# A change to a kernel

A Trainium2 kernel in Tile for eight cores. Each change is traced through the code before it is run; then its result is given, and at the end why.

## The inputs

From the reference program:

~~~python
D_MODEL = 1024
BATCH = 1
SEQ = 2048
DEPTH = 1
N_META = 16
SWA_HEADS = 8
SWA_KV_HEADS = 2
SWA_HEAD_DIM = 64
SWA_WIDTH = SWA_HEADS * SWA_HEAD_DIM
SWA_KV_WIDTH = SWA_KV_HEADS * SWA_HEAD_DIM
WINDOW = 128
GLA_HEADS = 4
GLA_WIDTH = D_MODEL - SWA_WIDTH
GLA_V_DIM = GLA_WIDTH // GLA_HEADS
GLA_K_DIM = GLA_V_DIM // 2
GLA_K_WIDTH = GLA_HEADS * GLA_K_DIM
GLA_GATE_RANK = 16
GLA_TAU = 16.0
GLA_CHUNK = 64
D_FF = ((8 * D_MODEL + 3 * 256 - 1) // (3 * 256)) * 256
LN_EPS = 1e-5
RMS_EPS = 1e-6
ALPHA = (2.0 * DEPTH) ** 0.25
BETA = (8.0 * DEPTH) ** -0.25
IN_SPLITS = (SWA_WIDTH, SWA_KV_WIDTH, SWA_KV_WIDTH,
             GLA_K_WIDTH, GLA_K_WIDTH, GLA_WIDTH,
             GLA_WIDTH, GLA_GATE_RANK)
D_IN = int(sum(IN_SPLITS))
NEG_INF = -1e30
kernel_name = "hymba_gla_swa_sink_alibi_deepnorm"
_drawn_inputs = setup_float32
def setup_float32(seed: int = 0) -> dict:
    key = jax.random.key(0)
    ks = jax.random.split(key, 20)
    f32 = jnp.float32
    nrm = lambda k, shape, s: jax.random.normal(k, shape, dtype=f32) * s
    col_scale = np.ones((D_IN,), dtype=np.float32)
    off = np.concatenate([[0], np.cumsum(IN_SPLITS)])
    col_scale[off[2]:off[3]] = BETA
    col_scale[off[5]:off[6]] = BETA
    return {
        "x": nrm(ks[0], (BATCH, SEQ, D_MODEL), 1.0),
        "meta_tokens": nrm(ks[1], (N_META, D_MODEL), 1.0),
        "ln_in_g": 1.0 + nrm(ks[2], (D_MODEL,), 0.02),
        "ln_in_b": nrm(ks[3], (D_MODEL,), 0.02),
        "w_in": nrm(ks[4], (DEPTH, D_MODEL, D_IN), D_MODEL ** -0.5) * jnp.asarray(col_scale),
        "b_in": nrm(ks[5], (DEPTH, D_IN), 0.02),
        "w_gate_lr2": nrm(ks[6], (DEPTH, GLA_GATE_RANK, GLA_K_WIDTH), GLA_GATE_RANK ** -0.5),
        "b_gate_lr2": nrm(ks[7], (DEPTH, GLA_K_WIDTH), 0.1),
        "attn_sinks": nrm(ks[8], (DEPTH, SWA_HEADS), 0.5),
        "gla_norm_g": 1.0 + nrm(ks[9], (DEPTH, GLA_V_DIM), 0.02),
        "w_out": nrm(ks[10], (DEPTH, D_MODEL, D_MODEL), BETA * D_MODEL ** -0.5),
        "ln1_g": 1.0 + nrm(ks[11], (DEPTH, D_MODEL), 0.02),
        "ln1_b": nrm(ks[12], (DEPTH, D_MODEL), 0.02),
        "w_ffn_gate": nrm(ks[13], (DEPTH, D_MODEL, D_FF), D_MODEL ** -0.5),
        "w_ffn_up": nrm(ks[14], (DEPTH, D_MODEL, D_FF), D_MODEL ** -0.5),
        "w_ffn_down": nrm(ks[15], (DEPTH, D_FF, D_MODEL), BETA * D_FF ** -0.5),
        "ln2_g": 1.0 + nrm(ks[16], (DEPTH, D_MODEL), 0.02),
        "ln2_b": nrm(ks[17], (DEPTH, D_MODEL), 0.02),
    }
def setup_float32(seed=0):
    import zlib
    import numpy as np
    out = dict(_drawn_inputs(seed))
    spreads = {}
    factors = {'meta_tokens': 3.889,
     'b_in': 4.463,
     'b_gate_lr2': 5.816,
     'attn_sinks': 8.0,
     'gla_norm_g': 8.0,
     'ln1_g': 2.723,
     'ln1_b': 2.767,
     'ln2_g': 2.86,
     'ln2_b': 2.874}
    for name, (base, spread) in spreads.items():
        noise = np.random.default_rng([zlib.crc32(name.encode()), seed]).standard_normal(out[name].shape)
        drawn = base * np.exp(spread * noise) if base else spread * noise
        out[name] = __import__('jax').numpy.asarray(drawn.astype(out[name].dtype))
    for name, factor in factors.items():
        out[name] = (out[name] * factor).astype(out[name].dtype)
    return out
def setup_inputs():
    return {k: jnp.asarray(v).astype(jnp.bfloat16) for k, v in setup_float32(0).items()}
~~~

## The kernel

This version passes the check below. Parts that the changes do not touch are left out, as marked.

~~~python
import numpy as np
import concourse.bass as bass
import concourse.tile as tile
from concourse import mybir
from concourse.libnrt import PhysicalAddress, get_dma_mask_from_physical, logical_to_physical_core_id
FP32 = mybir.dt.float32
BF16 = mybir.dt.bfloat16
AF = mybir.ActivationFunctionType
ALU = mybir.AluOpType
AX = mybir.AxisListType
ALPHA = 2.0 ** 0.25
LN_EPS = 1e-5
RMS_EPS = 1e-6
TAU = 16.0
# ... lines 15 to 17 left out
def kernel(tc, ins, outs):
# ... lines 19 to 21 left out
    b_in = ins["b_in"]
# ... lines 23 to 30 left out
    with ExitStack() as st:
        const = st.enter_context(tc.sbuf_pool(name="const", bufs=1))
        wts = st.enter_context(tc.sbuf_pool(name="wts", bufs=1))
        ps = st.enter_context(tc.psum_pool(name="ps", bufs=1))
        SPLIT = 5
        aT0 = const.tile([128, SPLIT, 256], BF16, name="aT0")
        aTs = [aT0[:, f] for f in range(SPLIT)]
        sgp = st.enter_context(tc.sbuf_pool(name="sgp", bufs=3))
        ET = mybir.EngineType
        h1T = const.tile([128, 8, 256], BF16, name="h1T")
        mix = st.enter_context(ExitStack())
# ... lines 42 to 50 stand in the diff
        every = act.tile([128, 8, 260], BF16, name="every")
        ccs = ExitStack()
        cc1 = ccs.enter_context(tc.collective(replica_groups=GROUPS, shared_outs=[every[:]], sems=1))
        warm = const.tile([128, 1], FP32, name="warm")
        nc.vector.memset(warm[:], 0.0)
        wz = const.tile([128, 512], BF16, name="wz")
        nc.vector.memset(wz[:], 0.0)
        vra = const.tile([34, 128], BF16, name="vra")
        vrb = const.tile([32, 128], BF16, name="vrb")
        nc.vector.memset(vrb[:], 0.0)
        hT = act.tile([128, 8, 402], BF16, name="hT")
# ... lines 62 to 67 stand in the diff
        pid = nc.sync.partition_id()
        xo = act.tile([128, 2, 1024], BF16, name="xo")
        xm = act.tile([16, 1024], BF16, name="xm")
        xh = act.tile([128, 1024], BF16, name="xh")
        own_off = pid * 256
        halo_off = (pid * 256 + 1920) % 2048
        nc.sync.dma_start(out=xo[:, 0, :], in_=x[0, bass.ds(own_off, 128), :])
        nc.sync.dma_start(out=xo[:, 1, :], in_=x[0, bass.ds(own_off + 128, 128), :])
# ... lines 76 to 97 stand in the diff
        def load_wi(a, b):
            nc.sync.dma_start(out=wi[:, :, a:b], in_=w_in_v[:, :, a:b])
        load_wi(0, 256)
# ... lines 101 to 103 left out
        bb = const.tile([128, 1152], BF16, name="bb")
        nc.sync.dma_start(out=bb[:, 0:128], in_=b_in[0:1, 640:768].to_broadcast([128, 128]))
        load_wi(256, 512)
        load_wi(1280, 1792)
        nc.sync.dma_start(out=bb[:, 128:1152], in_=b_in[0:1, 1280:2304].to_broadcast([128, 1024]))
# ... lines 109 to 113 left out
        wgu = []
# ... lines 115 to 120 left out
        def gu_tile(name="wgu"):
            return wts.tile([128, 2, 8, 256], BF16, name=name, tag="wgu", bufs=4)
# ... lines 123 to 131 left out
        ident = const.tile([128, 128], BF16, name="ident")
# ... lines 133 to 135 left out
        dist = const.tile([128, 2, 274], FP32, name="dist")
        prev_c = ((0, 128), (18, 146))
        cur_c = ((146, 274), (146, 274))
        meta_o = (128, 0)
        for blk in range(2):
# ... lines 141 to 150 left out
            m0 = meta_o[blk]
# ... lines 152 to 154 left out
        bias = const.tile([128, 2, 8, 274], FP32, name="bias")
        def bias_mul(h, eng):
            if eng == 0:
                nc.vector.tensor_scalar(out=bias[:, :, h, :], in0=dist[:], scalar1=-(2.0 ** -(h + 1)), scalar2=None, op0=ALU.mult)
            else:
                nc.scalar.mul(out=bias[:, :, h, :], in_=dist[:], mul=-(2.0 ** -(h + 1)))
# ... lines 161 to 163 left out
        V_LG, V_LB, V_Q, V_K, V_VS, V_QG, V_KG, V_VG, V_1G, V_1B, V_BG, V_GN, V_GL = 0, 8, 16, 20, 21, 22, 24, 26, 34, 42, 50, 52, 53
        vca = const.tile([128, 34], FP32, name="vca")
        vcb = const.tile([128, 20], FP32, name="vcb")
        def col(i, p0=0, p1=128, n=1):
            return vca[p0:p1, i:i + n] if i < 34 else vcb[p0:p1, i - 34:i - 34 + n]
        def pow_rs(rs, n=1):
            nc.gpsimd.tensor_tensor(out=rs, in0=rs, in1=neghalf[0:rs.shape[0], 0:n], op=ALU.pow)
        def ln_stats_dve(srcs, p, eps):
            stt = wk.tile([128, 2, 6], FP32, name="stt", tag="stt", bufs=4)
            for jj in range(2):
                nc.vector.bn_stats(out=stt[0:p, jj, :], in_=srcs[jj])
            mv = wk.tile([128, 2], FP32, name="mv", tag="mv", bufs=4)
            nc.vector.bn_aggr(out=mv[0:p, :], in_=stt[0:p].rearrange("p a b -> p (a b)"))
            rs = wk.tile([128, 1], FP32, name="rs", tag="rs", bufs=4)
            nc.vector.tensor_scalar(out=rs[0:p], in0=mv[0:p, 1:2], scalar1=eps, scalar2=None, op0=ALU.add)
            pow_rs(rs[0:p])
            return mv, rs
# ... lines 181 to 194 stand in the diff
        def ln_apply(src, p, mv, rs):
            nc.vector.tensor_scalar(out=src, in0=src, scalar1=mv[0:p, 0:1], scalar2=rs[0:p, :],
                                    op0=ALU.subtract, op1=ALU.mult)
        def evac_affine(eng, out_ap, in_ap, g_ap, b_ap):
            if eng == 0:
                nc.vector.tensor_scalar(out=out_ap, in0=in_ap, scalar1=g_ap, scalar2=b_ap,
                                        op0=ALU.mult, op1=ALU.add)
            else:
                ACTF(out=out_ap, in_=in_ap, func=AF.Identity, bias=b_ap, scale=g_ap)
        xs = [xo[:, t, :] for t in range(2)]
# ... lines 205 to 239 stand in the diff
        def own(tt):
            return slice(146 + tt * 128, 146 + (tt + 1) * 128)
        vce = const.tile([128, 6], FP32, name="vce")
        nc.vector.tensor_scalar(out=vce[:], in0=vca[:, 16:22], scalar1=0.125, scalar2=None, op0=ALU.mult)
        vcg = const.tile([128, 2], FP32, name="vcg")
        nc.vector.tensor_scalar(out=vcg[:], in0=vca[:, V_QG:V_QG + 2], scalar1=0.125, scalar2=None, op0=ALU.mult)
        qT = act.tile([128, 4, 256], BF16, name="qT")
        def q_proj(t, eng):
            p = projT(t * 128, 146, 402)
            if eng == 0:
                nc.vector.tensor_scalar(out=qT[:, t, :], in0=p[:, 0:256], scalar1=col(V_Q + t), scalar2=0.125,
                                        op0=ALU.add, op1=ALU.mult)
# ... lines 252 to 285 stand in the diff
        kT = act.tile([128, 2, 402], BF16, name="kT")
        p = projT(512, 0, 402)
        for g in range(2):
            gs, ot = slice(g * 64, (g + 1) * 64), slice((1 - g) * 64, (2 - g) * 64)
            ACTF(out=kT[gs, g, :], in_=p[gs, 0:402], func=AF.Identity, bias=col(V_K, g * 64, (g + 1) * 64))
            nc.vector.memset(kT[gs, g, 144:146], 0.0)
            nc.vector.tensor_copy(out=kT[ot, g, :], in_=kT[gs, g, :])
        cs = act.tile([128, 2, 274], FP32, name="cs")
        for ct in range(2):
            p = mm_ps()
            nc.tensor.matmul(p[:, 0:274], lhsT=wg2[:, ct * 128:(ct + 1) * 128], rhs=glT[:], start=True, stop=True)
            sp = wk.tile([128, 274], FP32, name="sp", tag="sp")
            ACTF(out=sp[:], in_=p[:, 0:274], func=AF.Softplus, scale=-1.0, bias=nbg[:, ct:ct + 1])
# ... lines 299 to 306 stand in the diff
                nc.tensor.matmul(p[:, i * 128:(i + 1) * 128], lhsT=hT[:, k, c0:c0 + 128], rhs=wi[:, k, 640:768],
                                 start=(k == 0), stop=(k == 7))
        nc.vector.tensor_tensor(out=vs[:, :, :, 0:64], in0=p[:, 0:384].rearrange("p (i g d) -> p i g d", i=3, g=2),
                                in1=bb[:, 0:128].rearrange("p (g d) -> p g d", g=2).unsqueeze(1).to_broadcast([128, 3, 2, 64]), op=ALU.add)
        btot = act.tile([128, 2, 2], FP32, name="btot")
        b128 = act.tile([128, 2, 2], FP32, name="b128")
        for par in range(2):
# ... lines 314 to 319 stand in the diff
            kc = (0, 128)[blk]
            jq, par, g = h // 2, h % 2, h // 4
            sp_ = mm_ps("sc")
            nc.tensor.matmul(sp_[:, 0:274], lhsT=qT[par * 64:(par + 1) * 64, jq, blk * 128:(blk + 1) * 128],
                             rhs=kT[par * 64:(par + 1) * 64, g, kc:kc + 274], start=True, stop=True)
            s_ = wk.tile([128, 274], FP32, name="s", tag="s", bufs=3)
            nm = wk.tile([128, 1], FP32, name="nm", tag="nm", bufs=4)
            nc.vector.tensor_tensor_reduce(out=s_[:], in0=sp_[:, 0:274], in1=bias[:, blk, h, :], scale=-1.0, scalar=3e38,
                                           op0=ALU.add, op1=ALU.min, accum_out=nm[:])
            ACTF(out=pts[blk][:, :, h], in_=s_[:], func=AF.Exp, scale=-1.0, bias=nm[:])
        def scores(blk, g):
            for h in range(4 * g, 4 * g + 4):
                score(blk, h)
        at = {}
        def at_m(blk):
            m0 = meta_o[blk]
            tpm = tp_ps("tpm")
            nc.tensor.transpose(tpm[:, 0:128], pts[blk][:, m0:m0 + 16, :].rearrange("p k h -> p (k h)"), ident[:])
            ptm = wk.tile([128, 128], BF16, name="ptm", tag="ptm")
            ACTF(out=ptm[:], in_=tpm[:, 0:128], func=AF.Copy)
            at[blk, "m"] = ptm
            at[blk, "o"] = wk.tile([128, 512], BF16, name="osb", tag="osb")
        def chunks(blk):
            return (((0, 128), 0), ((146, 274), 1)) if blk == 0 else (((18, 146), 1), ((146, 274), 2))
        def at_t(blk, g):
            P = pts[blk]
            tpa = tp_ps("tpa")
            for ci, ((c0, c1), _) in enumerate(chunks(blk)):
# ... lines 348 to 355 stand in the diff
            o_ps = mm_ps("o_ps")
            for t in range(4):
                for ci in range(2):
                    nc.tensor.matmul(o_ps[:, t * 65:(t + 1) * 65], lhsT=pta[:, ci, t * 128:(t + 1) * 128],
                                     rhs=vs[:, chunks(blk)[ci][1], g, :], start=(t == 0 and ci == 0), stop=False, skip_group_check=True)
# ... lines 361 to 363 left out
            den = wk.tile([128, 4, 1], FP32, name="den", tag="den")
            nc.vector.tensor_tensor(out=den[:], in0=ov[:, :, 64:65], in1=P[:, m0 + 16, g * 4:(g + 1) * 4].unsqueeze(2), op=ALU.add)
            nc.vector.reciprocal(out=den[:], in_=den[:])
            nc.vector.tensor_tensor(out=osb[:, g * 256:(g + 1) * 256].rearrange("p (t d) -> p t d", t=4), in0=ov[:, :, 0:64],
                                    in1=den[:].to_broadcast([128, 4, 64]), op=ALU.mult)
        def at_o(blk):
            osb = at[blk, "o"]
            tpo = tp_ps("tpo")
            for t in range(4):
                nc.tensor.transpose(tpo[:, t * 128:(t + 1) * 128], osb[:, t * 128:(t + 1) * 128], ident[:])
            ACTF(out=oT[:, 0:4, blk * 128:(blk + 1) * 128], in_=tpo[:, 0:512].rearrange("p (t q) -> p t q", t=4),
                 func=AF.Copy, scale=1.0 / ALPHA)
# ... lines 376 to 378 left out
        for ct in range(2):
            e = wk.tile([128, 274], BF16, name="es", tag="es")
            ACTF(out=e[:, 18:274], in_=cs[:, ct, 18:274], func=AF.Exp, scale=1.0 / TAU, bias=btot[:, ct, 0:1])
            ACTF(out=e[:, 0:16], in_=cs[:, ct, 0:16], func=AF.Exp, scale=1.0 / TAU, bias=btot[:, ct, 1:2])
# ... lines 383 to 394 stand in the diff
            p = projT(1024 + ct * 128, 128, 402)
            if ct == 0:
                ACTF(out=kgT[:, ct, :], in_=p[:, 0:274], func=AF.Identity, bias=col(V_KG + ct))
            else:
                nc.vector.tensor_scalar(out=kgT[:, ct, :], in0=p[:, 0:274], scalar1=col(V_KG + ct), scalar2=None, op0=ALU.add)
        for ct in range(2):
# ... lines 401 to 422 stand in the diff
            p = mm_ps()
            for k in range(8):
                nc.tensor.matmul(p[:], lhsT=hT[:, k, own(tt)], rhs=wi[:, k, 1280:1792], start=(k == 0), stop=(k == 7))
            nc.vector.tensor_tensor(out=vg[:, tt, :], in0=p[:], in1=bb[:, 128:640], op=ALU.add)
        kst = act.tile([128, 2, 256], BF16, name="kst")
        kstm = act.tile([16, 256], BF16, name="kstm")
        tp = tp_ps("tp_ks")
        for tt in range(2):
            for ct in range(2):
                nc.tensor.transpose(tp[:, tt * 256 + ct * 128: tt * 256 + (ct + 1) * 128],
                                    ks[:, ct, 18 + tt * 128:18 + (tt + 1) * 128], ident[:])
        for ct in range(2):
            nc.tensor.transpose(tp[0:16, 512 + ct * 128:512 + (ct + 1) * 128], ks[:, ct, 0:16], ident[:])
        nc.vector.tensor_copy(out=kst[:].rearrange("p a b -> p (a b)"), in_=tp[:, 0:512])
        nc.scalar.copy(out=kstm[:], in_=tp[0:16, 512:768])
# ... lines 438 to 449 left out
        for ct in range(2):
# ... lines 451 to 461 left out
        tp = tp_ps("tp_vm")
# ... lines 463 to 465 left out
        nc.scalar.copy(out=vgm[:], in_=tp[0:16, 0:512])
# ... lines 467 to 478 left out
        rg = act.tile([128, 2, 512], BF16, name="rg")
        def rg_proj(tt):
# ... lines 481 to 483 left out
            nc.vector.tensor_tensor(out=rg[:, tt, :], in0=p[:], in1=bb[:, 640:1152], op=ALU.add)
        at_m(0)
        at_t(0, 0)
        qg_proj(0, 1)
        at_t(0, 1)
        qg_proj(1, 0)
        sm_ps = mm_ps("sm_ps")
        for ct in range(2):
            for hh in range(2):
                h = 2 * ct + hh
                nc.tensor.matmul(sm_ps[hh * 64:(hh + 1) * 64, ct * 128:(ct + 1) * 128],
                                 lhsT=kstm[:, ct * 128 + hh * 64:ct * 128 + (hh + 1) * 64],
                                 rhs=vgm[:, h * 128:(h + 1) * 128], start=True, stop=True)
# ... lines 497 to 503 stand in the diff
        qm = act.tile([128, 2, 256], BF16, name="qm")
        km = act.tile([128, 2, 256], BF16, name="km")
        x1 = act.tile([128, 2, 256], BF16, name="x1")
        x2 = act.tile([128, 2, 256], BF16, name="x2")
        def decays(ct):
            b = cs[:, ct, 18:274]
            kk = kgT[:, ct, 18:274]
            dm, d1 = dms[ct]
            dmf = dm[:].rearrange("p c t -> p (c t)")
            e1 = wk.tile([128, 256], BF16, name="e1", tag="e1")
            ACTF(out=e1[:], in_=dmf, func=AF.Exp, scale=-1.0 / TAU)
            nc.vector.tensor_tensor(out=qm[:, ct, :], in0=qgT[:, ct, :], in1=e1[:], op=ALU.mult)
# ... lines 516 to 522 left out
            for par, src in ((0, kk), (1, qgT[:, ct, :])):
                v = lambda a: a.rearrange("p (h c t) -> p h c t", h=2, c=2)[:, :, par, :]
                nc.vector.tensor_tensor(out=v(x1[:, ct, :]), in0=v(src), in1=v(e3[:]), op=ALU.mult)
            e4 = wk.tile([128, 256], BF16, name="e4", tag="e4")
            for par in range(2):
                sl = slice(par * 128, (par + 1) * 128)
                ACTF(out=e4[:, sl], in_=b[:, sl], func=AF.Exp, scale=(1 - 2 * par) / TAU, bias=b128[:, ct, par:par + 1])
            nc.vector.tensor_tensor(out=x2[:, ct, 0:128], in0=kk[:, 0:128], in1=e4[:, 0:128], op=ALU.mult)
            nc.vector.tensor_tensor(out=x2[:, ct, 128:256], in0=qgT[:, ct, 128:256], in1=e4[:, 128:256], op=ALU.mult)
            e = wk.tile([128, 256], BF16, name="ei", tag="ei")
            ACTF(out=e[:], in_=b, func=AF.Exp, scale=-1.0 / TAU)
            nc.gpsimd.tensor_tensor(out=qi[:, ct, :], in0=qgT[:, ct, :], in1=e[:], op=ALU.mult)
        causal = const.tile([128, 128], FP32, name="causal")
# ... lines 536 to 550 stand in the diff
            hs = slice(hh * 64, (hh + 1) * 64)
            p = mm_ps()
            pv = p[:].rearrange("p (tt ct i) -> p tt ct i", tt=2, ct=2)
# ... lines 554 to 559 left out
            a = ad[hh]
            pf = p[:].rearrange("p (s i) -> p s i", s=4)
            af = a[:].rearrange("p tt ct i -> p (tt ct) i")
            nc.vector.tensor_tensor(out=af[0:64], in0=pf[0:64], in1=causal[0:64, :].unsqueeze(1).to_broadcast([64, 4, 128]), op=ALU.mult)
            nc.vector.tensor_tensor(out=af[64:128, :, 64:128], in0=pf[64:128, :, 64:128],
                                    in1=causal[64:128, 64:128].unsqueeze(1).to_broadcast([64, 4, 64]), op=ALU.mult)
        def cross(hh):
            hs = slice(hh * 64, (hh + 1) * 64)
# ... lines 568 to 570 left out
            a = act.tile([128, 2, 128], BF16, name=f"a2{hh}")
            nc.scalar.copy(out=a[:].rearrange("p c i -> p (c i)"), in_=p[:, 0:256])
            a2.append(a)
        for hh in range(2):
# ... lines 575 to 582 stand in the diff
        for ct in range(2):
            nc.vector.tensor_tensor(out=bm[:, ct, :], in0=every[:, :, 256 + ct], in1=every[:, :, 258 + ct], op=ALU.add)
            nc.vector.tensor_tensor(out=bm[:, ct, :], in0=bm[:, ct, :], in1=tab[:, 2:10], op=ALU.mult)
            pc = wk.tile([128, 8], FP32, name="pc", tag="pc")
# ... lines 587 to 593 stand in the diff
        dgs = {}
        for ct in range(2):
            for r in (0, 1, 2, 3, 4, 5, 6, 8):
                dg = wk.tile([128, 128], BF16, name="dg", tag="dg", bufs=6)
# ... lines 598 to 605 stand in the diff
        ops = {}
        def op_a(tt):
            pp = ops[tt] = [mm_ps("op") for _ in range(2)]
            for half in range(2):
                for j in range(4):
                    nc.tensor.matmul(pp[half][:, j * 128:(j + 1) * 128], lhsT=hT[:, half * 4 + j, own(tt)],
                                     rhs=ident[:], start=(j == 0), stop=False, skip_group_check=True)
            op_k(tt, range(4))
        def op_k(tt, kr):
            for k in kr:
                for half in range(2):
                    nc.tensor.matmul(ops[tt][half][:], lhsT=oT[:, k, tt * 128:(tt + 1) * 128], rhs=wo[:, k, half * 512:(half + 1) * 512],
                                     start=False, stop=(k == 7), skip_group_check=True)
        ogs = {}
        def og_mm(tt):
            o_ps = ogs[tt] = mm_ps("og_ps")
            for ct in range(2):
                for hh in range(2):
                    h = 2 * ct + hh
                    oh = o_ps[:, h * 128:(h + 1) * 128]
                    nc.tensor.matmul(oh, lhsT=ad[hh][:, tt, ct, :], rhs=vg[:, tt, h * 128:(h + 1) * 128],
                                     start=(h == 0), stop=False, skip_group_check=True)
                    if tt == 1:
                        nc.tensor.matmul(oh, lhsT=a2[hh][:, ct, :], rhs=vg[:, 0, h * 128:(h + 1) * 128],
                                         start=False, stop=False, skip_group_check=True)
            for ct in range(2):
                nc.tensor.matmul(o_ps[:, ct * 256:(ct + 1) * 256], lhsT=qi[:, ct, tt * 128:(tt + 1) * 128],
                                 rhs=sbd[:, ct].rearrange("p h d -> p (h d)"), start=False, stop=True, skip_group_check=True)
        def og_norm(tt):
            o_ps = ogs[tt]
            p0f = pts[0][:].rearrange("p k h -> p (k h)")
            sq = p0f[:, 1024:2048].bitcast(FP32).rearrange("p (h d) -> p h d", h=4)
            ACTF(out=sq.rearrange("p h d -> p (h d)"), in_=o_ps[:], func=AF.Square, scale=128.0 ** -0.5)
# ... lines 639 to 645 stand in the diff
                nc.vector.scalar_tensor_tensor(out=og[:, hs], in0=o_ps[:, hs], scalar=rs4[:, h:h + 1], in1=sr[:, tt, hs],
                                               op0=ALU.mult, op1=ALU.mult)
            ogs[tt] = og
        def og_t(tt):
            og = ogs[tt]
            tp = tp_ps("tp_og")
            for h in range(4):
                nc.tensor.transpose(tp[:, h * 128:(h + 1) * 128], og[:, h * 128:(h + 1) * 128], ident[:])
            nc.vector.tensor_scalar(out=oT[:, 4:8, tt * 128:(tt + 1) * 128], in0=tp[:, 0:512].rearrange("p (h q) -> p h q", h=4),
                                    scalar1=col(V_GN), scalar2=1.0 / ALPHA, op0=ALU.mult, op1=ALU.mult)
# ... lines 656 to 662 stand in the diff
            nc.vector.tensor_scalar(out=xn[:, 0:512], in0=pp[0][:], scalar1=mv[:, 0:1], scalar2=rs[:],
                                    op0=ALU.subtract, op1=ALU.mult)
# ... lines 665 to 675 stand in the diff
            n = c1 - c0
# ... lines 677 to 708 stand in the diff
        man.close()
        mix.close()
        act = st.enter_context(tc.sbuf_pool(name="ffn", bufs=1, reuse_waits="tile"))
        wk = st.enter_context(tc.sbuf_pool(name="wkf", bufs=2, reuse_waits="tile"))
        w_dn = ins["w_ffn_down"][0].rearrange("(k p) c -> p k c", p=128)
# ... lines 714 to 724 left out
        with tc.collective(replica_groups=GROUPS, shared_outs=[evs[:]], sems=3) as cc:
            piece = 0
            for tt in range(2):
                cuts = (0, 512, 1024) if tt == 0 else (0, 512, 768, 1024)
                pp = [mm_ps("dn") for _ in cuts[1:]]
# ... lines 730 to 740 left out
                stt = wk.tile([128, 4, 6], FP32, name="st4", tag="st4")
# ... lines 742 to 744 left out
                mv = wk.tile([128, 2], FP32, name="mv", tag="mv")
                nc.vector.bn_aggr(out=mv[:], in_=stt[:].rearrange("p a b -> p (a b)"))
                rs = wk.tile([128, 1], FP32, name="rs", tag="rs")
# ... lines 748 to 781 left out
~~~

## The check

Each version is built for the chip and then run in the instruction-level simulator with its race detector on. The run must end, and the outputs must be finite and agree with the reference within bounds. A version can fail by a data race, a semaphore race, a deadlock, NaN or inf, wrong values, a read of memory that it has not written, or a refusal by the build. The simulator fills memory that was never written with NaN and refuses most reads of bytes that still belong to an earlier tile. Tile gives a tile its slot at its first write; tiles of one tag take their slots in the order in which the code first writes them, while other ready work may be reordered; a deadlock over slots is found when the kernel is built.

## Change 1, to the kernel above

~~~diff
--- before.py
+++ after.py
@@ -42,9 +42,9 @@
         act = mix.enter_context(tc.sbuf_pool(name="act", bufs=1))
         wk = mix.enter_context(tc.sbuf_pool(name="wk", bufs=2))
         def mm_ps(name="mm"):
-            return ps.tile([128, 512], FP32, name=name, tag="mm", bufs=5)
+            return ps.tile([128, 512], FP32, name=name, tag="mm", bufs=6)
         def tp_ps(name="tp"):
-            return ps.tile([128, 1024], BF16, name=name, tag="tp", bufs=3)
+            return ps.tile([128, 1024], BF16, name=name, tag="tp", bufs=2)
         ACTF = nc.scalar.activation
         man = ExitStack()
         man.enter_context(tc.manual_schedule(engines={ET.PE, ET.Activation, ET.DVE, ET.Pool}))
@@ -62,6 +62,13 @@
         nc.vector.memset(hT[:, :, 144:146], 0.0)
         neghalf = const.tile([128, 4], FP32, name="neghalf")
         nc.vector.memset(neghalf[:], -0.5)
+        vs = act.tile([128, 3, 2, 65], BF16, name="vs")
+        nc.vector.memset(vs[:], 1.0)
+        ad = [act.tile([128, 2, 2, 128], BF16, name=f"ad{hh}") for hh in range(2)]
+        for hh in range(2):
+            nc.vector.memset(ad[hh][64:128, :, :, 0:64], 0.0)
+        sbd = act.tile([128, 2, 2, 128], BF16, name="sbd")
+        nc.vector.memset(sbd[:], 0.0)
         nsl = const.tile([128, 8], FP32, name="nsl")
         for h in range(8):
             nc.vector.memset(nsl[:, h:h + 1], -(2.0 ** -(h + 1)))
@@ -76,22 +83,13 @@
         nc.sync.dma_start(out=xh[:], in_=x[0, bass.ds(halo_off, 128), :])
         tab = const.tile([128, 16], FP32, name="tab")
         nc.sync.dma_start(out=tab[:], in_=table_d[bass.ds(pid, 1), :].to_broadcast([128, 16]))
-        def rows(t, r0, n, src):
-            nc.scalar.dma_start(out=t[r0:r0 + n, :], in_=src.rearrange("(a p) -> a p", p=128))
+        def rows(t, r0, n, src, eng=None):
+            (eng or nc.scalar).dma_start(out=t[r0:r0 + n, :], in_=src.rearrange("(a p) -> a p", p=128))
         nc.scalar.dma_start(out=xm[:], in_=ins["meta_tokens"][:, :])
         rows(vra, 0, 8, ins["ln_in_g"][:])
         rows(vra, 8, 8, ins["ln_in_b"][:])
         rows(vra, 16, 18, b_in[0, 0:2304])
         ACTF(out=warm[:], in_=warm[:], func=AF.Softplus)
-        nc.scalar.dma_start(out=vrb[19:20, 0:16], in_=b_in[0:1, 2304:2320])
-        wg2 = const.tile([16, 256], BF16, name="wg2")
-        nc.scalar.dma_start(out=wg2[:], in_=ins["w_gate_lr2"][0])
-        rows(vrb, 16, 2, ins["b_gate_lr2"][0, :])
-        sk = const.tile([128, 8], BF16, name="sk")
-        nc.scalar.dma_start(out=sk[:], in_=ins["attn_sinks"][0:1, :].to_broadcast([128, 8]))
-        rows(vrb, 18, 1, ins["gla_norm_g"][0, :])
-        rows(vrb, 0, 8, ins["ln1_g"][0, :])
-        rows(vrb, 8, 8, ins["ln1_b"][0, :])
         w_in = ins["w_in"]
         wi = wts.tile([128, 8, 2320], BF16, name="wi", tag="wi")
         w_in_v = w_in[0].rearrange("(k p) e -> p k e", p=128)
@@ -181,14 +179,14 @@
         pts = [act.tile([128, 274, 8], BF16, name=f"pt{b}") for b in range(2)]
         junk_v = pts[1][:].rearrange("p k h -> p (k h)")[:, 0:1024]
         def sums_act(src, p):
-            mv = wk.tile([128, 2], FP32, name="mva", tag="mva")
+            mv = wk.tile([128, 2], FP32, name="mva", tag="mva", bufs=3)
             ACTF(out=junk_v[0:p], in_=src, func=AF.Identity, scale=1.0 / 1024, accum_out=mv[0:p, 0:1])
             ACTF(out=junk_v[0:p], in_=src, func=AF.Square, scale=1.0 / 32, accum_out=mv[0:p, 1:2])
             return mv
         def sums_fin(mv, p, eps):
-            sq = wk.tile([128, 1], FP32, name="sq", tag="sq")
+            sq = wk.tile([128, 1], FP32, name="sq", tag="sq", bufs=3)
             nc.vector.tensor_tensor(out=sq[0:p], in0=mv[0:p, 0:1], in1=mv[0:p, 0:1], op=ALU.mult)
-            rs = wk.tile([128, 1], FP32, name="rsa", tag="rsa")
+            rs = wk.tile([128, 1], FP32, name="rsa", tag="rsa", bufs=3)
             nc.vector.scalar_tensor_tensor(out=rs[0:p], in0=mv[0:p, 1:2], scalar=eps, in1=sq[0:p], op0=ALU.add, op1=ALU.subtract)
             pow_rs(rs[0:p])
             return rs
@@ -205,35 +203,46 @@
         mask8 = const.tile([128, 8], FP32, name="mask8")
         nc.vector.tensor_reduce(out=mask8[:], in_=ident[:].rearrange("p (k h) -> p h k", h=8), axis=AX.X, op=ALU.add)
         mv_m = sums_act(xm[:], 16)
-        for h in (0, 1, 2):
-            bias_mul(h, 0)
-        for h in (3, 4):
-            bias_mul(h, 1)
+        bias_mul(3, 1)
+        ln0 = ln_stats_dve([xs[0][:, 0:512], xs[0][:, 512:1024]], 128, LN_EPS)
+        mv_1 = sums_act(xs[1], 128)
+        mv_h = sums_act(xh[:], 128)
+        bias_mul(4, 1)
         rs_m = sums_fin(mv_m, 16, LN_EPS)
-        ln0 = ln_stats_dve([xs[0][:, 0:512], xs[0][:, 512:1024]], 128, LN_EPS)
-        vca_ps = tp_ps("vca_ps")
-        nc.tensor.transpose(vca_ps[:, 0:34], vra[:], ident[0:34, 0:34])
-        mv_1 = sums_act(xs[1], 128)
-        nc.vector.tensor_copy(out=vca[:], in_=vca_ps[:, 0:34])
+        bias_mul(0, 0)
         rs_1 = sums_fin(mv_1, 128, LN_EPS)
         ln_apply(xs[0], 128, *ln0)
+        vca_ps = ps.tile([128, 1024], BF16, name="vca_ps", tag="mm", bufs=6)
+        nc.tensor.transpose(vca_ps[:, 0:34], vra[:], ident[0:34, 0:34])
+        nc.vector.tensor_copy(out=vca[:], in_=vca_ps[:, 0:34])
         tpo_ = [tp_ps("tp_own").rearrange("p (k c) -> p k c", k=4) for _ in range(2)]
         def tpose_own(t):
             for k in range(8):
                 nc.tensor.transpose(tpo_[k // 4][:, k % 4, t * 128:(t + 1) * 128], xs[t][:, k * 128:(k + 1) * 128], ident[:])
         tpose_own(0)
+        rs_h = sums_fin(mv_h, 128, LN_EPS)
         ln_apply(xs[1], 128, mv_1, rs_1)
         tpose_own(1)
-        lnh = ln_stats_dve([xh[:, 0:512], xh[:, 512:1024]], 128, LN_EPS)
-        for k in range(8):
-            evac_affine(k % 2, hT[:, k, 146:402], tpo_[k // 4][:, k % 4, :], col(V_LG + k), col(V_LB + k))
-            if k == 3:
-                ln_apply(xm[:], 16, mv_m, rs_m)
-        ln_apply(xh[:], 128, *lnh)
+        ln_apply(xm[:], 16, mv_m, rs_m)
+        ln_apply(xh[:], 128, mv_h, rs_h)
+        KO = (0, 4, 1, 5, 2, 6, 3, 7)
+        for k in KO:
+            evac_affine(k // 4, hT[:, k, 146:402], tpo_[k // 4][:, k % 4, :], col(V_LG + k), col(V_LB + k))
+        wg2 = const.tile([16, 256], BF16, name="wg2")
+        sk = const.tile([128, 8], BF16, name="sk")
+        nc.gpsimd.dma_start(out=vrb[19:20, 0:16], in_=b_in[0:1, 2304:2320])
+        nc.gpsimd.dma_start(out=wg2[:], in_=ins["w_gate_lr2"][0])
+        rows(vrb, 16, 2, ins["b_gate_lr2"][0, :], nc.gpsimd)
+        rows(vrb, 18, 1, ins["gla_norm_g"][0, :], nc.gpsimd)
+        rows(vrb, 0, 8, ins["ln1_g"][0, :], nc.gpsimd)
+        rows(vrb, 8, 8, ins["ln1_b"][0, :], nc.gpsimd)
+        nc.gpsimd.dma_start(out=sk[:], in_=ins["attn_sinks"][0:1, :].to_broadcast([128, 8]))
+        bias_mul(1, 0)
+        bias_mul(2, 0)
         def projT(cols, r0, r1, m=128):
             p = mm_ps()
             n = r1 - r0
-            for k in range(8):
+            for k in KO:
                 nc.tensor.matmul(p[0:m, 0:n], lhsT=wi[:, k, cols:cols + m], rhs=hT[:, k, r0:r1],
                                  start=(k == 0), stop=(k == 7))
             return p
@@ -252,34 +261,34 @@
             else:
                 ACTF(out=qT[:, t, :], in_=p[:, 0:256], func=AF.Identity, scale=0.125, bias=vce[:, t:t + 1])
         q_proj(0, 1)
+        q_proj(1, 0)
         tpx = [tp_ps("tp_aux").rearrange("p (k c) -> p k c", k=4) for _ in range(2)]
         for k in range(8):
             nc.tensor.transpose(tpx[k // 4][:, k % 4, 128:144], xm[:, k * 128:(k + 1) * 128], ident[0:16, 0:16])
         for k in range(8):
             nc.tensor.transpose(tpx[k // 4][:, k % 4, 0:128], xh[:, k * 128:(k + 1) * 128], ident[:])
-        for k in range(8):
-            evac_affine(k % 2, hT[:, k, 0:144], tpx[k // 4][:, k % 4, 0:144], col(V_LG + k), col(V_LB + k))
-        q_proj(1, 0)
+        for k in KO:
+            evac_affine(k // 4, hT[:, k, 0:144], tpx[k // 4][:, k % 4, 0:144], col(V_LG + k), col(V_LB + k))
         vcb_ps = tp_ps("vcb_ps")
         nc.tensor.transpose(vcb_ps[:, 0:32], vrb[:], ident[0:32, 0:32])
         nc.vector.tensor_copy(out=vcb[:], in_=vcb_ps[:, 0:20])
         nbg = act.tile([128, 2], FP32, name="nbg")
         nc.vector.tensor_scalar(out=nbg[:], in0=col(V_BG, n=2), scalar1=-1.0, scalar2=None, op0=ALU.mult)
-        for blk in range(2):
-            m0 = meta_o[blk]
-            nc.gpsimd.tensor_copy(out=bias[:, blk, 0:5, m0 + 16:m0 + 17], in_=sk[:, 0:5].unsqueeze(2))
         nslp = const.tile([128, 8], FP32, name="nslp")
         nc.gpsimd.tensor_scalar(out=nslp[:], in0=nsl[:], scalar1=tab[:, 0:1], scalar2=None, op0=ALU.mult)
         halo_m = const.tile([128, 1], FP32, name="halo_m")
         nc.gpsimd.tensor_scalar(out=halo_m[:], in0=tab[:, 1:2], scalar1=-1.0, scalar2=None, op0=ALU.mult)
         def bias_fix(h0, h1):
-            nc.gpsimd.tensor_scalar(out=bias[:, 0, h0:h1, 0:128], in0=bias[:, 0, h0:h1, 0:128],
+            nc.vector.tensor_scalar(out=bias[:, 0, h0:h1, 0:128], in0=bias[:, 0, h0:h1, 0:128],
                                     scalar1=halo_m[:], scalar2=None, op0=ALU.add)
             for blk in range(2):
                 m0 = meta_o[blk]
                 nc.gpsimd.tensor_tensor(out=bias[:, blk, h0:h1, m0:m0 + 16], in0=bias[:, blk, h0:h1, m0:m0 + 16],
                                         in1=nslp[:, h0:h1].unsqueeze(2).to_broadcast([128, h1 - h0, 16]), op=ALU.add)
+                nc.gpsimd.tensor_copy(out=bias[:, blk, h0:h1, m0 + 16:m0 + 17], in_=sk[:, h0:h1].unsqueeze(2))
         bias_fix(0, 4)
+        for h in (5, 6, 7):
+            nc.gpsimd.tensor_scalar(out=bias[:, :, h, :], in0=dist[:], scalar1=-(2.0 ** -(h + 1)), scalar2=None, op0=ALU.mult)
         p = projT(2304, 128, 402, m=16)
         glT = act.tile([16, 274], BF16, name="glT")
         nc.vector.tensor_scalar(out=glT[:], in0=p[0:16, 0:274], scalar1=col(V_GL, 0, 16), scalar2=None, op0=ALU.add)
@@ -299,8 +308,6 @@
             for a, b in ((18, 274), (0, 16)):
                 nc.vector.tensor_tensor_scan(out=cs[:, ct, a:b], data0=sp[:, a:b], data1=sp[:, a:b], initial=0.0,
                                              op0=ALU.add, op1=ALU.bypass)
-        vs = act.tile([128, 3, 2, 65], BF16, name="vs")
-        nc.gpsimd.memset(vs[:], 1.0)
         p = mm_ps()
         for i, c0 in enumerate((0, 146, 274)):
             for k in range(8):
@@ -314,6 +321,20 @@
             nc.vector.tensor_scalar(out=b128[:, :, par:par + 1], in0=cs[:, :, 145:146], scalar1=(2 * par - 1) / TAU, scalar2=None, op0=ALU.mult)
         nc.vector.tensor_scalar(out=btot[:, :, 0:1], in0=cs[:, :, 273:274], scalar1=-1.0 / TAU, scalar2=None, op0=ALU.mult)
         nc.vector.tensor_scalar(out=btot[:, :, 1:2], in0=cs[:, :, 15:16], scalar1=-1.0 / TAU, scalar2=None, op0=ALU.mult)
+        dms = []
+        for ct in range(2):
+            b = cs[:, ct, 18:274]
+            bc = b.rearrange("p (c t) -> p c t", c=4)
+            rf = wk.tile([128, 4, 1], FP32, name="rf", tag="rf")
+            nc.gpsimd.tensor_tensor(out=rf[:], in0=bc[:, :, 0:1], in1=bc[:, :, 63:64], op=ALU.add)
+            nc.gpsimd.tensor_scalar(out=rf[:], in0=rf[:], scalar1=0.5, scalar2=None, op0=ALU.mult)
+            dm = wk.tile([128, 4, 64], FP32, name="dm", tag="dm")
+            nc.gpsimd.tensor_tensor(out=dm[:], in0=bc, in1=rf[:].to_broadcast([128, 4, 64]), op=ALU.subtract)
+            nc.gpsimd.tensor_scalar(out=dm[:], in0=dm[:], scalar1=85.0 * TAU, scalar2=-85.0 * TAU, op0=ALU.min, op1=ALU.max)
+            d1 = wk.tile([128, 2, 2, 64], FP32, name="d1", tag="d1")
+            nc.gpsimd.tensor_tensor(out=d1[:], in0=b.rearrange("p (h c t) -> p h c t", h=2, c=2),
+                                    in1=bc[:, 0:4:2, 63:64].unsqueeze(3).to_broadcast([128, 2, 2, 64]), op=ALU.subtract)
+            dms.append((dm, d1))
         oT = act.tile([128, 8, 256], BF16, name="oT")
         vbd = act.tile([128, 8, 65], BF16, name="vbd")
         def score(blk, h):
@@ -348,8 +369,10 @@
                 for t in range(4):
                     nc.tensor.transpose(tpa[:, ci * 512 + t * 128:ci * 512 + (t + 1) * 128], P[:, c0:c1, g * 4 + t], ident[:])
             pta = wk.tile([128, 2, 512], BF16, name="pta", tag="pta", bufs=2)
-            nc.vector.tensor_copy(out=pta[:, 0], in_=tpa[:, 0:512])
-            nc.scalar.copy(out=pta[:, 1], in_=tpa[:, 512:1024])
+            if g == 0:
+                nc.vector.tensor_copy(out=pta[:].rearrange("p a b -> p (a b)"), in_=tpa[:])
+            else:
+                nc.scalar.copy(out=pta[:].rearrange("p a b -> p (a b)"), in_=tpa[:])
             at[blk, g] = pta
         def at_v(blk, g):
             pta, ptm, osb, P, m0 = at[blk, g], at[blk, "m"], at[blk, "o"], pts[blk], meta_o[blk]
@@ -383,12 +406,6 @@
             es.append(e)
         nc.gpsimd.tensor_copy(out=snd[:, 256:258].unsqueeze(2), in_=btot[:, :, 0:1])
         nc.gpsimd.tensor_tensor(out=snd[:, 258:260].unsqueeze(2), in0=btot[:, :, 0:1], in1=snd[:, 256:258].unsqueeze(2), op=ALU.subtract)
-        for h in (5, 6, 7):
-            nc.gpsimd.tensor_scalar(out=bias[:, :, h, :], in0=dist[:], scalar1=-(2.0 ** -(h + 1)), scalar2=None, op0=ALU.mult)
-        for blk in range(2):
-            m0 = meta_o[blk]
-            nc.gpsimd.tensor_copy(out=bias[:, blk, 5:8, m0 + 16:m0 + 17], in_=sk[:, 5:8].unsqueeze(2))
-        bias_fix(4, 8)
         scores(0, 0)
         kgT = act.tile([128, 2, 274], BF16, name="kgT")
         for ct in range(2):
@@ -401,22 +418,9 @@
             e = es[ct]
             nc.vector.tensor_tensor(out=ks[:, ct, 0:16], in0=kgT[:, ct, 0:16], in1=e[:, 0:16], op=ALU.mult)
             nc.vector.tensor_tensor(out=ks[:, ct, 18:274], in0=kgT[:, ct, 18:274], in1=e[:, 18:274], op=ALU.mult)
-        dms = []
-        for ct in range(2):
-            b = cs[:, ct, 18:274]
-            bc = b.rearrange("p (c t) -> p c t", c=4)
-            rf = wk.tile([128, 4, 1], FP32, name="rf", tag="rf")
-            nc.gpsimd.tensor_tensor(out=rf[:], in0=bc[:, :, 0:1], in1=bc[:, :, 63:64], op=ALU.add)
-            nc.gpsimd.tensor_scalar(out=rf[:], in0=rf[:], scalar1=0.5, scalar2=None, op0=ALU.mult)
-            dm = wk.tile([128, 4, 64], FP32, name="dm", tag="dm")
-            nc.gpsimd.tensor_tensor(out=dm[:], in0=bc, in1=rf[:].to_broadcast([128, 4, 64]), op=ALU.subtract)
-            nc.gpsimd.tensor_scalar(out=dm[:], in0=dm[:], scalar1=85.0 * TAU, scalar2=-85.0 * TAU, op0=ALU.min, op1=ALU.max)
-            d1 = wk.tile([128, 2, 2, 64], FP32, name="d1", tag="d1")
-            nc.gpsimd.tensor_tensor(out=d1[:], in0=b.rearrange("p (h c t) -> p h c t", h=2, c=2),
-                                    in1=bc[:, 0:4:2, 63:64].unsqueeze(3).to_broadcast([128, 2, 2, 64]), op=ALU.subtract)
-            dms.append((dm, d1))
         q_proj(2, 0)
         q_proj(3, 1)
+        bias_fix(4, 8)
         scores(0, 1)
         vg = act.tile([128, 2, 512], BF16, name="vg")
         for tt in range(2):
@@ -497,7 +501,6 @@
         smeta = act.tile([128, 256], BF16, name="smeta")
         nc.scalar.copy(out=smeta[:], in_=sm_ps[:, 0:256])
         at_v(0, 0)
-        scores(1, 0)
         at_v(0, 1)
         rg_proj(0)
         qi = act.tile([128, 2, 256], BF16, name="qi")
@@ -536,15 +539,10 @@
         nc.gpsimd.memset(causal[:], 1.0)
         nc.gpsimd.affine_select(out=causal[:], in_=causal[:], compare_op=ALU.is_ge, fill=0.0,
                                 base=0, pattern=[[1, 128]], channel_multiplier=-1)
-        ad = [act.tile([128, 2, 2, 128], BF16, name=f"ad{hh}") for hh in range(2)]
-        for hh in range(2):
-            nc.gpsimd.memset(ad[hh][64:128, :, :, 0:64], 0.0)
-        sbd = act.tile([128, 2, 2, 128], BF16, name="sbd")
-        nc.gpsimd.memset(sbd[:], 0.0)
         decays(0)
         at_o(0)
         decays(1)
-        scores(1, 1)
+        scores(1, 0)
         rg_proj(1)
         a2 = []
         def intra(hh):
@@ -575,8 +573,6 @@
             intra(hh)
         for hh in range(2):
             cross(hh)
-        at_m(1)
-        at_t(1, 0)
         bm = act.tile([128, 2, 8], FP32, name="bm")
         wgt = act.tile([128, 2, 9], FP32, name="wgt")
         pcs = []
@@ -587,7 +583,6 @@
             nc.vector.tensor_tensor_scan(out=pc[:], data0=bm[:, ct, :], data1=bm[:, ct, :], initial=0.0, op0=ALU.add, op1=ALU.bypass)
             ACTF(out=wgt[:, ct, 0:8], in_=pc[:], func=AF.Exp, scale=-1.0, bias=pc[:, 7:8])
             ACTF(out=wgt[:, ct, 8:9], in_=pc[:, 7:8], func=AF.Exp)
-        at_t(1, 1)
         for ct in range(2):
             nc.vector.tensor_tensor(out=wgt[:, ct, 0:8], in0=wgt[:, ct, 0:8], in1=tab[:, 2:10], op=ALU.mult)
         si_ps = mm_ps("si_ps")
@@ -598,8 +593,6 @@
                 nc.vector.tensor_scalar(out=dg[:], in0=ident[:], scalar1=wgt[:, ct, r:r + 1], scalar2=None, op0=ALU.mult)
                 src = every[:, r, ct * 128:(ct + 1) * 128] if r < 8 else smeta[:, ct * 128:(ct + 1) * 128]
                 nc.tensor.matmul(si_ps[:, ct * 128:(ct + 1) * 128], lhsT=dg[:], rhs=src, start=(r == 0), stop=(r == 8))
-        sr = act.tile([128, 2, 512], BF16, name="sr")
-        ACTF(out=sr[:].rearrange("p a b -> p (a b)"), in_=rg[:].rearrange("p a b -> p (a b)"), func=AF.Silu)
         for hh in range(2):
             hs = slice(hh * 64, (hh + 1) * 64)
             nc.vector.tensor_copy(out=sbd[hs, :, hh, :], in_=si_ps[hs, 0:256].rearrange("p (c d) -> p c d", c=2))
@@ -639,7 +632,8 @@
             rs4 = wk.tile([128, 4], FP32, name="rs4", tag="rs4")
             nc.vector.tensor_reduce(out=rs4[:], in_=sq, axis=AX.X, op=ALU.add)
             nc.vector.tensor_scalar(out=rs4[:], in0=rs4[:], scalar1=RMS_EPS, scalar2=None, op0=ALU.add)
-            pow_rs(rs4[:], 4)
+            ACTF(out=rs4[:], in_=rs4[:], func=AF.Sqrt)
+            nc.vector.reciprocal(out=rs4[:], in_=rs4[:])
             og = p0f[:, tt * 512:(tt + 1) * 512]
             for h in range(4):
                 hs = slice(h * 128, (h + 1) * 128)
@@ -656,7 +650,15 @@
         xns = {}
         def ln1_a(tt):
             pp = ops[tt]
-            mv, rs = ln_stats_dve([pp[0][:], pp[1][:]], 128, LN_EPS / ALPHA ** 2)
+            stt = wk.tile([128, 2, 6], FP32, name="stt", tag="stt", bufs=4)
+            for jj in range(2):
+                nc.vector.bn_stats(out=stt[:, jj, :], in_=pp[jj][:])
+            mv = wk.tile([128, 2], FP32, name="mv", tag="mv", bufs=4)
+            nc.vector.bn_aggr(out=mv[:], in_=stt[:].rearrange("p a b -> p (a b)"))
+            rs = wk.tile([128, 1], FP32, name="rs", tag="rs", bufs=4)
+            nc.vector.tensor_scalar(out=rs[:], in0=mv[:, 1:2], scalar1=LN_EPS / ALPHA ** 2, scalar2=None, op0=ALU.add)
+            ACTF(out=rs[:], in_=rs[:], func=AF.Sqrt)
+            nc.vector.reciprocal(out=rs[:], in_=rs[:])
             xn = xo[:, tt, :]
             nmr = wk.tile([128, 1], FP32, name="nmr", tag="nmr")
             nc.vector.scalar_tensor_tensor(out=nmr[:], in0=mv[:, 0:1], scalar=-1.0, in1=rs[:], op0=ALU.mult, op1=ALU.mult)
@@ -665,11 +667,11 @@
             ACTF(out=xn[:, 512:1024], in_=pp[1][:], func=AF.Identity, bias=nmr[:], scale=rs[:])
         def ln1_b(tt):
             xn = xo[:, tt, :]
-            tp = tp_ps("tp_h1")
+            tps = [tp_ps("tp_h1") for _ in range(2)]
             for k in range(8):
-                nc.tensor.transpose(tp[:, k * 128:(k + 1) * 128], xn[:, k * 128:(k + 1) * 128], ident[:])
-            for k in range(8):
-                evac_affine(k % 2, h1T[:, k, tt * 128:(tt + 1) * 128], tp[:, k * 128:(k + 1) * 128],
+                nc.tensor.transpose(tps[k // 4][:, (k % 4) * 128:(k % 4 + 1) * 128], xn[:, k * 128:(k + 1) * 128], ident[:])
+            for k in KO:
+                evac_affine(k // 4, h1T[:, k, tt * 128:(tt + 1) * 128], tps[k // 4][:, (k % 4) * 128:(k % 4 + 1) * 128],
                             col(V_1G + k), col(V_1B + k))
         def gate_up(f, c0, c1):
             t, jf = wgu[f]
@@ -677,32 +679,39 @@
             pg = mm_ps("pg")
             pu = mm_ps("pu")
             for gi, p in enumerate((pg, pu)):
-                for k in range(8):
+                for k in KO:
                     nc.tensor.matmul(p[:, 0:n], lhsT=t[:, gi, k, jf * 128:(jf + 1) * 128], rhs=h1T[:, k, c0:c1],
                                      start=(k == 0), stop=(k == 7))
             sg = sgp.tile([128, 256], BF16, name="sg", tag="sg", bufs=3)
             ACTF(out=sg[:, 0:n], in_=pg[:, 0:n], func=AF.Silu)
             nc.vector.scalar_tensor_tensor(out=aTs[f][:, c0:c1], in0=pu[:, 0:n], scalar=1.0 / ALPHA, in1=sg[:, 0:n],
                                            op0=ALU.mult, op1=ALU.mult)
+        scores(1, 1)
+        sr = act.tile([128, 2, 512], BF16, name="sr")
+        ACTF(out=sr[:].rearrange("p a b -> p (a b)"), in_=rg[:].rearrange("p a b -> p (a b)"), func=AF.Silu)
+        og_mm(0)
+        og_mm(1)
+        op_a(0)
+        og_norm(0)
+        at_m(1)
+        at_t(1, 0)
+        og_t(0)
+        at_t(1, 1)
+        op_k(0, range(4, 8))
         at_v(1, 0)
-        op_a(0)
+        ln1_a(0)
         at_v(1, 1)
-        og_mm(0)
-        og_norm(0)
+        og_norm(1)
         at_o(1)
-        og_mm(1)
-        og_norm(1)
-        og_t(0)
-        op_k(0, range(4, 8))
-        ln1_a(0)
+        og_t(1)
         op_a(1)
-        og_t(1)
+        ln1_b(0)
         op_k(1, range(4, 8))
-        ln1_b(0)
-        ln1_a(1)
         for f in range(SPLIT):
             gate_up(f, 0, 128)
-            if f == 1:
+            if f == 0:
+                ln1_a(1)
+            if f == 2:
                 ln1_b(1)
         for f in range(SPLIT):
             gate_up(f, 128, 256)
~~~

### Trace

1. Hunks in the diff's order.
 - `mm` 5→6 and `tp` 3→2 PSUM slots.
 - `vs`, `ad`, `sbd` allocated early, their memsets on Vector.
 - `rows` gains `eng`; the `vrb`, `wg2`, `sk` loads move to `nc.gpsimd`.
 - `mva`, `sq`, `rsa` get bufs=3.
 - Layer-norm front reordered: `xh` through `sums_act`, `vca_ps` under tag `mm`, `KO` order, evacuation by `k // 4`.
 - `q_proj(1,0)` before `tpx`; `bias_fix` holds the sink copy and a Vector halo add; heads 5 to 7 earlier.
 - `dms` earlier; `pta` copied whole by one engine.
 - `scores(1,*)`, `at_m(1)`, `at_t(1,*)`, `sr` moved later.
 - `pow_rs` replaced by Sqrt plus reciprocal in `og_norm` and `ln1_a`.
 - `ln1_b` uses two `tp` tiles; the tail is reordered.

2. PSUM space. `mm` is [128,512] FP32, 2048 bytes; `tp` is [128,1024] BF16, 2048 bytes. 6+2 = 8 banks, the same eight as 5+3. `vca_ps` is 2048 bytes under tag `mm` with `bufs=6`, matching `mm_ps`. It fits exactly.

3. Does a leftover bf16 transpose in an `mm` slot spoil a later sum? The Trainium skill's PSUM page says a start matmul clears the bits over the whole bank and overwrites. Later users begin with a start: `projT` at k=0, `op_a` at j=0, `og_mm` at h=0. Closed.

4. `KO = (0, 4, 1, 5, 2, 6, 3, 7)` with `start=(k == 0), stop=(k == 7)`. The first element is 0 and the last is 7, so start really is issued first and stop last, in both `projT` and `gate_up`. A permutation that does not begin with 0 would have broken the sum; this one does not.

5. Deadlock on `tp` with two slots. The engines are scheduled by hand, so each runs in written order; a cycle needs a first write whose slot is freed only by something written later.
 - `tpo_` takes both; `evac_affine(k // 4, hT[:, k, 146:402]...)` reads them before the `tpx` transposes.
 - `tpx` takes both; eight evacuations precede `vcb_ps`.
 - `tp_ks`, `tp_vm`, `tpm`, `tpa`, `tpo`, `tp_og` are each written and evacuated before the next is opened.
 - `ln1_b` opens two; the preceding `og_t(1)` is fully read, and `at_o(1)` before it. The second `ln1_b` follows the eight evacuations of the first.
 No point needs a third.

6. Deadlock on `mm` with six. The tail: `og_mm(0)` A, `og_mm(1)` B, `op_a(0)` C and D, `at_v(1,0)` E, `at_v(1,1)` F, `op_a(1)` G and H. A is last read in `og_norm(0)` and B in `og_norm(1)`, both before `op_a(1)`. C and D are last read in `ln1_a(0)`, also before. Then `gate_up(0)` takes C and D, `gate_up(1)` takes E and F, and `gate_up(2)` needs G and H, last read by `ln1_a(1)`, written under `if f == 0`. The frees all precede. With five slots, A to D plus E would also have been at the limit; six leaves room.

7. Order of data in that tail. `op_a(1)` runs `op_k(1, range(4))`, which reads `oT[:, 0:4, 128:256]`, written by `at_o(1)` just above. `op_k(0, range(4, 8))` reads what `og_t(0)` wrote; `op_k(1, range(4, 8))` follows `og_t(1)`. `ln1_a(0)` follows `op_k(0, 4..8)`. `gate_up(f, 0, 128)` needs only `ln1_b(0)`; `ln1_b(1)` at f=2 precedes the `gate_up(f, 128, 256)` loop. `og_norm` reads `sr`, written before `og_mm(0)`; `rg_proj(0)` and `rg_proj(1)` precede it. Every read has an earlier writer.

8. `pts[0]` doubles as scratch in `og_norm`: `sq` on elements 1024:2048 and `og` on `tt*512`. Are scores of block 0 still wanted? Their readers are `at_m(0)`, `at_t(0,*)` and `at_v(0,*)`, all earlier. `pts[1]` is scratch through `junk_v` only in `sums_act`, now three uses, all before `scores(1,0)`. Block 1's weights in `pts[1]` are not touched by `og_norm`.

9. The three statistics `mv_m`, `mv_1`, `mv_h` live together: with two slots `mv_h` would wait on Activation for `mv_m` or `mv_1`, last read in `ln_apply(xm...)` and `ln_apply(xs[1]...)`, both written later. `bufs=3` holds all three, and likewise `rsa` for `rs_m`, `rs_1`, `rs_h`. `sums_act` gives mean by 1/1024 and mean square by (1/32)² = 1/1024; `sums_fin` forms variance plus eps. So `xh` normalises as before. `ln0` still uses `mv`/`rs` with four slots.

10. `vca` is read by `evac_affine` through `col(V_LG + k)`; its Vector copy precedes. Between `tpose_own(0)` and `tpose_own(1)` the tiles `tpo_` are only written; evacuation starts after both. `xm` and `xh` are normalised before the `tpx` transposes. `q_proj(1,0)` reads only `hT` columns 146:402, already evacuated.

11. Bias. Heads 0,1,2 come from Vector, 3,4 from Activation, 5,6,7 from Pool. Does `bias_fix(0, 4)` see heads 1 and 2? `bias_mul(1, 0)` and `bias_mul(2, 0)` stand before `projT` is even defined. Head 4 and heads 5 to 7 are written before `bias_fix(4, 8)`, which precedes `scores(0, 1)`. Sinks: block 0 column 144, block 1 column 16; meta 128:144 and 0:16; halo 0:128 of block 0. All three are disjoint, so their order is free, and each head gets one of each. `halo_m` is made on Pool before the Vector add. All operands there are SBUF, legal for both engines.

12. Loads on `nc.gpsimd`: no cast, no transpose, SBUF targets. `vrb` is zeroed on Vector first, rows 0 to 19 are then overwritten, and `vcb_ps` transposes rows 0 to 31. `wg2` and `sk` are created before their loads, and read in the `cs` matmul and `bias_fix`, both later. The DMA page's warning about Vector 2-port modes delaying Pool descriptors is delay, not a hang, since the Vector instructions end.

13. Early memsets. `vs` gets 1.0, then columns 0:64 are overwritten, leaving column 64. `ad[64:128, :, :, 0:64]` is zero and `intra` writes the other parts. `sbd` zero, then the diagonal `sbd[hs, :, hh, :]`. Same tiles and sizes, written once before use.

14. `dms` needs `cs` only, complete by then. Two `dm` and two `d1` are live with bufs 2; `decays(0)` and `decays(1)` read them. Printed lines open no third.

15. `pta`: the eight transposes fill 0:1024, so `tpa[:]` is fully written before one engine copies it; one bank, one reader. `pta` bufs=2: `at_v(0,0)` and `at_v(0,1)` precede `at_t(1,0)`.

16. Sqrt: `ACTF(out=rs[:], in_=rs[:], func=AF.Sqrt)` then `nc.vector.reciprocal`. The ScalarE page warns about Rsqrt and Reciprocal there, and its advice for Rsqrt also pairs a Vector reciprocal with Sqrt. It measures Sqrt at 58 ULP over [1,2), small beside bf16. Inputs are a variance or a mean square plus a positive eps. The functions seen stay below eight table sets.

17. Growth of SBUF is one more slot of three tiny tiles; no sum is called for.

18. No fault found. The riskiest new accesses are the tail's `mm` tiles and the two-slot `tp`; `ln1_a(1)` at `f == 0` and the in-order evacuations close them. The forecast is a pass, with the residue in left-out lines.

Verdict before the run: it passes the check (chance of passing: 87 in 100).

### Result

The version passed the check.

## Why change 1 passed

A near version deadlocked:

~~~text
concourse.bass_interp.DeadlockException: Deadlock detected!
Tile mva_269 (needed by I-270, InstActivation from kernel.py::183) is waiting for a slot of tag 'mva' (without tag= or offset=, a tile's tag is its name) of pool 'wk' (bufs=2); all of that tag's slots are held by mva_254, mva_266.
Tile tp_own_288 (needed by I-293, InstMatmult from kernel.py::220) is waiting for a slot of tag 'tp' of pool 'ps' (bufs=2); all of that tag's slots are held by tp_own_287, vca_ps_285.
Tile wgm_193 (needed by I-194, InstDMACopy from kernel.py::116) is waiting for a slot of tag 'wi' of pool 'wts' (bufs=1); all of that tag's slots are held by wi_163.
[cut]
~~~

From that version to this one:

~~~diff
--- before.py
+++ after.py
@@ -180,12 +180,12 @@
         junk_v = pts[1][:].rearrange("p k h -> p (k h)")[:, 0:1024]
         def sums_act(src, p):
-            mv = wk.tile([128, 2], FP32, name="mva", tag="mva")
+            mv = wk.tile([128, 2], FP32, name="mva", tag="mva", bufs=3)
             ACTF(out=junk_v[0:p], in_=src, func=AF.Identity, scale=1.0 / 1024, accum_out=mv[0:p, 0:1])
             ACTF(out=junk_v[0:p], in_=src, func=AF.Square, scale=1.0 / 32, accum_out=mv[0:p, 1:2])
             return mv
         def sums_fin(mv, p, eps):
-            sq = wk.tile([128, 1], FP32, name="sq", tag="sq")
+            sq = wk.tile([128, 1], FP32, name="sq", tag="sq", bufs=3)
             nc.vector.tensor_tensor(out=sq[0:p], in0=mv[0:p, 0:1], in1=mv[0:p, 0:1], op=ALU.mult)
-            rs = wk.tile([128, 1], FP32, name="rsa", tag="rsa")
+            rs = wk.tile([128, 1], FP32, name="rsa", tag="rsa", bufs=3)
             nc.vector.scalar_tensor_tensor(out=rs[0:p], in0=mv[0:p, 1:2], scalar=eps, in1=sq[0:p], op0=ALU.add, op1=ALU.subtract)
             pow_rs(rs[0:p])
@@ -213,6 +213,7 @@
         rs_1 = sums_fin(mv_1, 128, LN_EPS)
         ln_apply(xs[0], 128, *ln0)
-        vca_ps = tp_ps("vca_ps")
+        vca_ps = ps.tile([128, 1024], BF16, name="vca_ps", tag="mm", bufs=6)
         nc.tensor.transpose(vca_ps[:, 0:34], vra[:], ident[0:34, 0:34])
+        nc.vector.tensor_copy(out=vca[:], in_=vca_ps[:, 0:34])
         tpo_ = [tp_ps("tp_own").rearrange("p (k c) -> p k c", k=4) for _ in range(2)]
         def tpose_own(t):
@@ -223,5 +224,4 @@
         ln_apply(xs[1], 128, mv_1, rs_1)
         tpose_own(1)
-        nc.vector.tensor_copy(out=vca[:], in_=vca_ps[:, 0:34])
         ln_apply(xm[:], 16, mv_m, rs_m)
         ln_apply(xh[:], 128, mv_h, rs_h)
~~~

The easiest place to break is the layer-norm front, where three statistics now overlap. `mv_h = sums_act(xh[:], 128)` is the third `mva` tile, after `mv_m` and `mv_1`. Their last readers, `ln_apply(xm[:], 16, mv_m, rs_m)` and `ln_apply(xs[1], 128, mv_1, rs_1)`, stand on Vector behind `rs_h = sums_fin(mv_h, 128, LN_EPS)`.

With two slots Activation waits for a slot, and Vector, in written order, waits for `mv_h`: a cycle. The message names it: `mva_269` waits while `mva_254` and `mva_266` hold both slots. `bufs=3` breaks it. `rsa` needs three as well, since `rs_h` is written before `rs_m` and `rs_1` are last read (two slots there alone: not run). `sq` is read at once, so the code does not need its third slot.

The second wait is likely a consequence. `tp_own_288` lacks a slot because `vca_ps_285` holds one, and its freeing copy stood on Vector after the blocked `rs_h`. Moving `vca_ps` to tag `mm`, with its copy straight after the transpose, leaves both `tp` slots to `tpo_`. The `wgm_193` wait is likely downstream.

The deciding rule is from the code and the message: a tile waits when all its tag's slots are held, and at least one holder's last read must not depend on the waiter or on work held up behind it.

On a chip. No chip run of this version is shown, and a pass in the simulator leaves that open.

The trace in hindsight. The forecast was right. Step 9 decided it: it names the `mva` wait on Activation, and `rsa` too. Steps 2 and 10 note `vca_ps` under `mm` and its early copy, but no step says what it would do under `tp`.

Step 6 is false in "`gate_up(2)` needs G and H": those hold two of six slots, the reads in `at_v`, `ln1_a(0)` and earlier `gate_up` calls free the other four, and the message shows a wait only when all slots are held. Its "With five slots, A to D plus E would also have been at the limit" is false too: `og_norm(0)` reads A for the last time before `at_v(1, 0)` writes E, so only B to E, four tiles, are alive there.

Step 12 is false in "rows 0 to 19 are then overwritten": row 19 gets columns 0:16 only, the rest stays zero.

Step 16's "below eight table sets" was a guess. The pass settles the doubts over slots and the Sqrt path in the simulator.

To carry over. When statistics computed on one engine are hoisted ahead of their consumers on another engine kept in written order, count the tiles of each tag alive before the first one's last read and compare with `bufs`.
